# A change to a kernel

A Trainium2 kernel in Tile. Each change is traced through the code before it is run; then its result is given, and at the end why.

## The inputs

From the reference program:

~~~python
D_MODEL = 1024
BATCH = 1
SEQ = 512
DEPTH = 1
GRID_W = 64
N_Q_HEADS = 16
N_KV_HEADS = 4
HEAD_DIM = 64
ROPE_THETA = 10000.0
Q_BLOCK = 128
SSD_EXPAND = 2
D_INNER = SSD_EXPAND * D_MODEL
SSD_HEAD_DIM = 64
N_SSD_HEADS = D_INNER // SSD_HEAD_DIM
N_SSD_GROUPS = 4
D_STATE = 128
D_CONV = 5
CHUNK = 128
D_FF = 4 * D_MODEL
EPS = 1e-6
ATTN_Q_DIM = N_Q_HEADS * HEAD_DIM
ATTN_KV_DIM = N_KV_HEADS * HEAD_DIM
CONV_DIM = D_INNER + 2 * N_SSD_GROUPS * D_STATE
D_IN_PROJ = ATTN_Q_DIM + 2 * ATTN_KV_DIM + CONV_DIM + D_INNER + 2 * N_SSD_HEADS + 2 * D_MODEL
DEPTH_2 = 2
N_A = max(1, DEPTH_2 // 2)
N_B = DEPTH_2 - N_A
D_RNN = 1280
RNN_BLOCKS = 10
RNN_BW = D_RNN // RNN_BLOCKS
CONV_WIDTH = 4
LRU_C = 8.0
N_HEADS = 8
QK_NOPE = 128
QK_ROPE = 64
V_DIM = 128
KV_RANK = 256
Q_RANK = 384
ATTN_SCALE = (QK_NOPE + QK_ROPE) ** -0.5
_drawn_inputs = setup_inputs
def setup_inputs(seed=0):
    out = dict(first_inputs(seed))
    for name, value in second_inputs(seed + 1).items():
        if name != "x":
            out[name + "_2"] = value
    return out
def setup_inputs(seed=0):
    import zlib
    import numpy as np
    out = dict(_drawn_inputs(seed))
    spreads = {}
    factors = {'norm1_w': 8.0,
     'norm2_w': 5.822,
     'q_norm_w': 8.0,
     'k_norm_w': 8.0,
     'conv_b': 8.0,
     'ssd_D': 8.0,
     'ssd_norm_w': 8.0,
     'norm_a_2': 4.027,
     'b_rg_2': 8.0,
     'b_ig_2': 8.0,
     'norm_kv_2': 8.0,
     'kv_norm_2': 8.0,
     'norm_b_2': 8.0,
     'q_norm_2': 8.0,
     'final_norm_2': 2.839}
    for name, (base, spread) in spreads.items():
        noise = np.random.default_rng([zlib.crc32(name.encode()), seed]).standard_normal(out[name].shape)
        drawn = base * np.exp(spread * noise) if base else spread * noise
        out[name] = __import__('jax').numpy.asarray(drawn.astype(out[name].dtype))
    for name, factor in factors.items():
        out[name] = (out[name] * factor).astype(out[name].dtype)
    return out
~~~

## The kernel

This version passes the check below. Parts that the changes do not touch are left out, as marked.

~~~python
from contextlib import ExitStack, contextmanager
import concourse.bass as bass
import concourse.tile as tile
from concourse import mybir
F32 = mybir.dt.float32
F32R = mybir.dt.float32r
AF = mybir.ActivationFunctionType
ALU = mybir.AluOpType
AX = mybir.AxisListType
PSUM = bass.MemoryType.PSUM
T = 512
NT = 4
# ... lines 13 to 27 stand in the diff
        self.stack = []
        self.lo_n = 0
    @contextmanager
    def phase(self, nt=0, nbig=0, side="left"):
        i = self.nm("p")
        with ExitStack() as st:
            def pool(n, bufs):
                return st.enter_context(self.tc.tile_pool(name=n + i, bufs=bufs, side=side, reuse_waits="tile"))
            p = {"sm": pool("sm", 2), "c": pool("c", 1)}
            if nt:
                p["t"] = pool("t", nt)
            if nbig:
                p["big"] = pool("big", nbig)
            self.stack.append(p)
            yield
            self.stack.remove(p)
    def pool(self, k):
        return next(p[k] for p in reversed(self.stack) if k in p)
    def nm(self, s):
        self.n += 1
        return f"{s}{self.n}"
    def c(self, shape, name, dt=F32):
        return self.pool("c").tile(shape, dt, name=name, tag=name)
    def t(self, name="t", dt=F32, shape=(128, 512)):
        return self.pool("t").tile(list(shape), dt, tag="t", name=self.nm(name))
    def big(self, name, dt=F32):
        return self.pool("big").tile([128, 8, 512], dt, tag="big", name=self.nm(name))
    def ps(self, shape=(128, 512), name="px"):
        return self.px.tile(list(shape), F32, tag="px", name=self.nm(name))
    def pm(self, shape=(128, 512), name="pm"):
        return self.mm.tile(list(shape), F32, tag="mm", name=self.nm(name))
    def small(self, shape, tag, dt=F32, bufs=2):
        return self.pool("sm").tile(list(shape), dt, tag=tag, name=self.nm(tag), bufs=bufs)
    def dump(self, name, ap):
        if name in self.dbg:
            self.nc.sync.dma_start(out=self.dbg[name], in_=ap)
    def weight(self, ap):
        nc = self.nc
        n = 1
        for s in ap.shape[1:]:
            n *= s
        raw = self.wr.tile([128, 1024], F32, tag="wr", name=self.nm("wr"))
        hi = self.wh.tile([128, 1024], F32R, tag="wh", name=self.nm("wh"))
        lo = self.wl.tile([128, 1024], F32R, tag="wl", name=self.nm("wl"))
        v = [x[:, :n].rearrange("p (k m) -> p k m", k=ap.shape[1]) for x in (raw, hi, lo)]
        nc.sync.dma_start(out=v[0], in_=ap)
        nc.scalar.copy(out=hi[:, :n], in_=raw[:, :n])
        self.lo_n += 1
        eng = nc.gpsimd if self.lo_n % 3 == 0 else nc.vector
        eng.tensor_tensor(out=lo[:, :n], in0=raw[:, :n], in1=r32(hi[:, :n]), op=ALU.subtract)
        return v[1], v[2]
    def split(self, hi, lo, src, eng=None):
        self.nc.scalar.copy(out=hi, in_=src)
        (eng or self.nc.vector).tensor_tensor(out=lo, in0=src, in1=r32(hi), op=ALU.subtract)
    def mm3(self, out, lh, ll, rh, rl, start, stop):
        m = self.nc.tensor.matmul
# ... lines 84 to 106 stand in the diff
    def gemm_tm(self, blocks, lhs, evac, n):
        for b, blk in enumerate(blocks):
            pss = [self.pm() for _ in range(NT)]
            tot = sum(ap.shape[1] for ap in blk)
            k0 = 0
            for ap in blk:
                wh, wl = self.weight(ap)
                for t in range(NT):
                    for kk in range(ap.shape[1]):
                        lh, ll = lhs(k0 + kk)
                        s = slice(t * 128, t * 128 + 128)
                        self.mm3(pss[t][:, :n], lh[:, s], ll[:, s], wh[:, kk], wl[:, kk],
                                 k0 + kk == 0, k0 + kk == tot - 1)
                k0 += ap.shape[1]
# ... lines 121 to 137 stand in the diff
        x = self.c(shape, name + "_s")
        (eng or self.nc.sync).dma_start(out=x, in_=self.a[name] if src is None else src)
        return x
    def mod_tiles(self, js):
        nc = self.nc
        for j in js:
            w = self.wr.tile([128, 1024], F32, tag="wr", name=self.nm("wada"))
            nc.sync.dma_start(out=w, in_=self.a["w_ada"][j])
            nc.vector.scalar_tensor_tensor(out=w, in0=w, scalar=1.0, in1=self.cs, op0=ALU.mult,
                                           op1=ALU.mult, accum_out=self.modc[:, j:j + 1])
    def transpose_norm(self, xt, rs, outs):
        nc = self.nc
        for t in range(NT):
# ... lines 151 to 153 left out
            for kg in range(2):
                p = self.ps((128, 4, 128), "pt")
                for k in range(4):
                    kk = kg * 4 + k
# ... lines 158 to 167 left out
    def token_stats(self, x, t, dst, d=1024):
        nc = self.nc
        j = self.small([128, 1024], "xn")
        ss = self.small([128, 1], "ss", bufs=4)
        nc.scalar.activation(out=j, in_=x, func=AF.Square, accum_out=ss)
        self.rstd(ss, d, None, out=dst)
# ... lines 174 to 179 left out
        nc.vector.reciprocal(out=z, in_=z)
# ... lines 181 to 189 left out
        self.modc = self.c([128, 48], "modc")
        self.bada = self.load("b_ada", [128, 48])
        self.n1 = self.load("norm1_w", [128, 8])
        self.n2 = self.load("norm2_w", [128, 8])
    def block1_start(self):
# ... lines 195 to 198 left out
        th = self.small([128, 1024], "xn")
        nc.scalar.activation(out=th, in_=cb, func=AF.Tanh, scale=0.5)
        nc.vector.scalar_tensor_tensor(out=self.cs, in0=th, scalar=1.0, in1=cb, op0=ALU.add, op1=ALU.mult)
        nc.vector.tensor_scalar(out=self.cs, in0=self.cs, scalar1=0.5, scalar2=None, op0=ALU.mult)
    def mod_cols(self, j0, n):
        s = slice(j0, j0 + n)
# ... lines 205 to 226 stand in the diff
        nc, a = self.nc, self.a
        self.convw = self.load("conv_w", [128, 24, 5])
        self.convb = self.load("conv_b", [128, 24])
        for x in (self.convw, self.convb):
# ... lines 231 to 234 left out
        acol = self.load("A_log", [128, 1])
        nc.scalar.activation(out=acol, in_=acol, func=AF.Exp)
# ... lines 237 to 243 stand in the diff
        nc.vector.tensor_copy(out=self.sel, in_=sel0)
        self.csb = self.c([128, 512], "csb", F32R)
        self.tk1 = self.c([128, 4, 128], "tk1")
        self.tk2 = self.c([128, 4, 128], "tk2")
        self.dcy = self.c([128, 2, 64], "dcy")
        def evac(m, ps):
            x = self.t("dtx")
            nc.scalar.activation(out=x, in_=ps, func=AF.Identity, bias=dtb)
            dt = self.t("dt")
            self.softplus(dt, x, [self.t("sp"), self.t("sp"), self.t("sp")])
            av = self.t("av")
            nc.vector.tensor_scalar(out=av, in0=dt, scalar1=acol, scalar2=None, op0=ALU.mult)
# ... lines 256 to 262 stand in the diff
                nc.vector.tensor_copy(out=cs[p:p + 32], in_=inc[p:p + 32])
                nc.vector.memset(cs[p + 32:p + 64, :, 0:1], 0.0)
                nc.vector.tensor_copy(out=cs[p + 32:p + 64, :, 1:128], in_=inc[p + 32:p + 64, :, 0:127])
# ... lines 266 to 282 left out
            for src, dst in ((dv, self.tk1), (t2, self.tk2)):
                p = self.ps((128, 4, 128))
                for c in range(4):
                    nc.tensor.transpose(out=p[:, c], in_=src[:, c], identity=self.ident)
                nc.scalar.copy(out=dst, in_=p)
            p = self.ps((128, 2, 64))
            for c in (1, 2):
# ... lines 290 to 321 stand in the diff
                nc.tensor.transpose(out=p[:, c], in_=xsT[i][:, c * 128:c * 128 + 128], identity=self.ident)
            nc.scalar.copy(out=xtm[:, :, i * 128:i * 128 + 128], in_=p)
        Btm = self.t("Btm", shape=(128, 4, 128))
        p = self.ps((128, 4, 128))
# ... lines 326 to 331 stand in the diff
            nc.tensor.matmul(p[:, c], lhsT=BT[:, s], rhs=CT[:, s], start=True, stop=True)
        cb = []
        for i in range(2):
# ... lines 335 to 361 stand in the diff
                eo = hb(self.tk2[:, cc, 64 + o:64 + o + 8])
                if cc in seen:
                    y = self.t("yo")
                    nc.vector.tensor_tensor(out=v8(y), in0=v8(p), in1=eo, op=ALU.mult)
                    nc.gpsimd.tensor_tensor(out=yoff[:, cc], in0=yoff[:, cc], in1=y, op=ALU.add)
# ... lines 367 to 379 stand in the diff
                h = g * 8 + j * 2 + hh
                pf = self.ps((128, 4, 128), "pf")
                pg = self.ps((128, 4, 128), "pg")
                for p, s in ((pf, h), (pg, 32 + h)):
                    nc.tensor.matmul(p.rearrange("p c l -> p (c l)"), lhsT=self.sel[:, s:s + 1].to_broadcast([128, 128]),
# ... lines 385 to 387 left out
                for c in range(4):
                    k = self.tk1[:, c]
                    nc.scalar.activation(out=e[:, c], in_=pg[:, c], func=AF.Identity, scale=-1.0,
                                         bias=k[:, 32 + h:33 + h])
                    nc.vector.scalar_tensor_tensor(out=e[:, c], in0=pf[:, c], scalar=k[:, h:h + 1], in1=e[:, c],
                                                   op0=ALU.subtract, op1=ALU.min)
                    nc.scalar.activation(out=w[:, c], in_=cb[1][:, c], func=AF.Identity, scale=k[:, 96 + h:97 + h])
                    nc.vector.scalar_tensor_tensor(out=w[:, c], in0=cb[0][:, c], scalar=k[:, 64 + h:65 + h],
                                                   in1=w[:, c], op0=ALU.mult, op1=ALU.add)
# ... lines 397 to 402 stand in the diff
                nc.tensor.matmul(y[:, s], lhsT=yoff[:, c, j * 128:j * 128 + 128], rhs=self.ident, start=True,
                                 stop=False, skip_group_check=True)
                for hh in range(2):
                    nc.tensor.matmul(y[64 * hh:64 * hh + 64, s], lhsT=xtm[:, c, (j * 2 + hh) * 64:(j * 2 + hh) * 64 + 64],
                                     rhs=Ms[hh][:, c], start=False, stop=True, skip_group_check=True)
            i = g * 4 + j
# ... lines 409 to 460 stand in the diff
        nc.vector.tensor_reduce(out=nmax, in_=p, axis=AX.X, op=ALU.max, negate=True)
        e = self.t("pr")
        s = self.small([128, 1], "psum", bufs=4)
        nc.scalar.activation(out=e[:, :n], in_=p, func=AF.Exp, bias=nmax, accum_out=s)
        nc.vector.reciprocal(out=s, in_=s)
        if half:
            nc.vector.tensor_scalar(out=e[:, :n], in0=e[:, :n], scalar1=s, scalar2=0.5, op0=ALU.mult, op1=ALU.mult)
# ... lines 468 to 478 stand in the diff
            A = self.c([128, 4, 64], nme + "A")
            B = self.c([128, 4, 64], nme + "B")
            for o, src, i in ((A, cos, 0), (B, sin, 1)):
# ... lines 482 to 570 stand in the diff
                self.split(mh[:, m], ml[:, m], th)
            self.gemm_cm([[a["w_attn_out"][m]]], lambda k: (oh[:, k], ol[:, k]), evac)
# ... lines 573 to 586 left out
    def residual_setup(self):
        nc, a = self.nc, self.a
        xb = self.big("x")
        xv = xb.rearrange("p a b -> p (a b)").rearrange("p (t d) -> p t d", t=NT)
        for t in range(NT):
            nc.sync.dma_start(out=xv[:, t], in_=a["x"][t])
        self.xv = xv
# ... lines 594 to 604 left out
    def mlp(self):
        nc, a, xv = self.nc, self.a, self.xv
        rs = self.c([128, NT], "rs2")
# ... lines 608 to 612 left out
        hh, hl = self.big("h2", F32R), self.big("h2", F32R)
        self.transpose_norm(lambda t: xv[:, t], lambda t: rs[:, t:t + 1], [(g2, self.modc[:, 24:32], hh, hl)])
        for ch in range(4):
            rt = []
            def evac(m, ps):
                r = self.t("r")
                nc.scalar.activation(out=r, in_=ps, func=AF.Relu)
                nc.gpsimd.tensor_tensor(out=r, in0=r, in1=r, op=ALU.mult)
                hi, lo = self.t("rh", F32R), self.t("rl", F32R)
                self.split(hi, lo, r)
                rt.append((hi, lo))
            self.gemm_cm([[a["w_mlp1"][ch * 8 + m]] for m in range(8)], lambda k: (hh[:, k], hl[:, k]), evac,
                         halves=4 if ch == 0 else 0)
# ... lines 626 to 628 left out
    def rglru(self):
        nc, a = self.nc, self.a
        xv = self.xv
        rs = self.c([128, NT], "rsa")
# ... lines 633 to 635 left out
        hh, hl = self.big("ha", F32R), self.big("ha", F32R)
# ... lines 637 to 650 left out
        nc.vector.tensor_scalar(out=spn, in0=sp, scalar1=-4.0, scalar2=None, op0=ALU.mult)
        rhs = lambda k: (hh[:, k], hl[:, k])
# ... lines 653 to 658 stand in the diff
                def evac(m, ps):
                    pad = self.pool("sm").tile([128, 516], F32, tag="pad", name=self.nm("pad"))
                    nc.gpsimd.memset(pad[:, 0:3], 0.0)
                    nc.scalar.copy(out=pad[:, 3:515], in_=ps)
                    nc.vector.tensor_scalar(out=xb, in0=pad[:, 0:512], scalar1=cw[:, i, 0:1], scalar2=col(cb),
                                            op0=ALU.mult, op1=ALU.add)
                    for j in range(1, 4):
                        nc.vector.scalar_tensor_tensor(out=xb, in0=pad[:, j:j + 512], scalar=cw[:, i, j:j + 1],
                                                       in1=xb, op0=ALU.mult, op1=ALU.add)
# ... lines 668 to 670 left out
                pr, pi = self.ps(), self.ps()
                nc.tensor.matmul(pr, lhsT=wg[:, 0], rhs=xb, start=True, stop=True)
                nc.tensor.matmul(pi, lhsT=wg[:, 1], rhs=xb, start=True, stop=True)
                th, ti, ty = self.t("thr"), self.t("thi"), self.t("ty")
                nc.scalar.activation(out=th, in_=pr, func=AF.Tanh, scale=0.5, bias=col(br))
                nc.scalar.activation(out=ti, in_=pi, func=AF.Tanh, scale=0.5, bias=col(bi))
                nc.scalar.activation(out=ty, in_=th, func=AF.Tanh, scale=col(spp), bias=col(spp))
# ... lines 678 to 686 stand in the diff
                    nc.scalar.activation(out=s, in_=ps, func=AF.Tanh, scale=0.5)
# ... lines 688 to 695 stand in the diff
                nc.vector.tensor_tensor(out=vv[j], in0=vv[j], in1=sg[j], op=ALU.mult)
                hi, lo = self.t("yh", F32R), self.t("yl", F32R)
                self.split(hi, lo, vv[j])
                yT.append((hi, lo))
# ... lines 700 to 704 left out
    def rope(self, dst_hi, dst_lo, src, cos, sin, nh):
# ... lines 706 to 708 left out
        m1 = self.t("rp", shape=(128, nh, 64))
        m2 = self.t("rp", shape=(128, nh, 64))
# ... lines 711 to 718 left out
    def mla_in(self):
        nc, a = self.nc, self.a
        xv = self.xv
        keep = self.stack[-2]["t"]
        def kt(name):
            return keep.tile([128, 512], F32R, tag="t", name=self.nm(name))
        rs = self.c([128, NT], "rsb")
# ... lines 726 to 733 left out
        kh, kl = self.big("hk", F32R), self.big("hk", F32R)
# ... lines 735 to 768 left out
        self.kr = []
# ... lines 770 to 786 left out
    def mla(self):
        nc, a, xv, ckT, cqT, kr = self.nc, self.a, self.xv, self.ckT, self.cqT, self.kr
# ... lines 789 to 796 left out
        for half in range(2):
# ... lines 798 to 817 left out
            for hh in range(4):
# ... lines 819 to 839 left out
                for kt in range(4):
# ... lines 841 to 845 left out
                    ph, pl = self.t("ph", F32R), self.t("pl", F32R)
# ... lines 847 to 864 left out
def emit(tc, a, out, dbg=None, stages=("b1", "b2")):
    with ExitStack() as ctx:
        b = Build(tc, ctx, a, out, dbg)
        tail = ctx.enter_context(ExitStack())
        with b.phase():
            b.setup()
            if "b1" in stages:
                b.mod_setup()
                with ExitStack() as A:
                    A.enter_context(b.phase(nbig=3))
                    b.block1_start()
# ... lines 876 to 893 stand in the diff
                    b.mh, b.ml = b.big("mh", F32R), b.big("ml", F32R)
                    b.merge()
# ... lines 896 to 900 left out
            else:
                tail.enter_context(b.phase(nbig=1, side="right"))
                xb = b.big("x")
# ... lines 904 to 953 left out
    ws = i["w_ssd_out"][0].reshape(4, 4, 128, 4, 2, 128)
# ... lines 955 to 988 left out
    th = f(10000.0)
# ... lines 990 to 1014 left out
~~~

## The check

Each version is built for the chip and then run in the instruction-level simulator with its race detector on. The run must end, and the outputs must be finite and agree with the reference within bounds. A version can fail by a data race, a semaphore race, a deadlock, NaN or inf, wrong values, a read of memory that it has not written, or a refusal by the build. The simulator fills memory that was never written with NaN and refuses most reads of bytes that still belong to an earlier tile. Tile gives a tile its slot at its first write; tiles of one tag take their slots in the order in which the code first writes them, while other ready work may be reordered; a deadlock over slots is found when the kernel is built.

## Change 1, to the kernel above

~~~diff
--- before.py
+++ after.py
@@ -13,15 +13,18 @@
 EPS = 1e-6
 SCALE_B = (128 + 64) ** -0.5
 NEG = -1.0e30
+WB = 3
+NSSD = 34
+NATT = 21
 def r32(ap):
     return ap.bitcast(F32)
 class Build:
     def __init__(self, tc, ctx, a, out, dbg=None):
         self.tc, self.nc, self.a, self.out, self.dbg = tc, tc.nc, a, out, dbg or {}
         enter = ctx.enter_context
-        self.wr = enter(tc.tile_pool(name="wr", bufs=4))
-        self.wh = enter(tc.tile_pool(name="wh", bufs=4))
-        self.wl = enter(tc.tile_pool(name="wl", bufs=4))
+        self.wr = enter(tc.tile_pool(name="wr", bufs=WB))
+        self.wh = enter(tc.tile_pool(name="wh", bufs=WB))
+        self.wl = enter(tc.tile_pool(name="wl", bufs=WB))
         self.mm = enter(tc.tile_pool(name="mm", bufs=4, space=PSUM))
         self.px = enter(tc.tile_pool(name="px", bufs=4, space=PSUM))
         self.n = 0
@@ -84,23 +87,28 @@
         m(out, lhsT=lh, rhs=rh, start=start, stop=False)
         m(out, lhsT=lh, rhs=rl, start=False, stop=False)
         m(out, lhsT=ll, rhs=rh, start=False, stop=stop)
-    def gemm_cm(self, blocks, rhs, evac, halves=0):
+    def gemm_cm(self, blocks, rhs, evac, halves=0, kouter=0):
         m = 0
         while m < len(blocks):
-            n = min(halves, len(blocks) - m) if m == 0 and halves else 1
+            n = min(halves or kouter, len(blocks)) if m == 0 and (halves or kouter) else 1
             pss = [self.pm() for _ in range(n)]
-            ws = [[self.weight(ap) for ap in blocks[m + i]] for i in range(n)]
-            cuts = [(0, 256), (256, 512)] if n > 1 else [(0, 512)]
+            ws = []
+            for i in range(n):
+                w = []
+                for ap in blocks[m + i]:
+                    wh, wl = self.weight(ap)
+                    w += [(wh[:, kk], wl[:, kk]) for kk in range(ap.shape[1])]
+                ws.append(w)
+            kt = len(ws[0])
+            cuts = [(0, 256), (256, 512)] if n > 1 and halves else [(0, 512)]
+            ks = [[k] for k in range(kt)] if n > 1 and kouter else [range(kt)]
             for c0, c1 in cuts:
-                for i in range(n):
-                    k = 0
-                    tot = sum(ap.shape[1] for ap in blocks[m + i])
-                    for (wh, wl), ap in zip(ws[i], blocks[m + i]):
-                        for kk in range(ap.shape[1]):
+                for kr in ks:
+                    for i in range(n):
+                        for k in kr:
                             rh, rl = rhs(k)
-                            self.mm3(pss[i][:, c0:c1], wh[:, kk], wl[:, kk], rh[:, c0:c1], rl[:, c0:c1],
-                                     k == 0, k == tot - 1)
-                            k += 1
+                            self.mm3(pss[i][:, c0:c1], ws[i][k][0], ws[i][k][1], rh[:, c0:c1], rl[:, c0:c1],
+                                     k == 0, k == kt - 1)
             for i in range(n):
                 evac(m + i, pss[i])
             m += n
@@ -121,17 +129,19 @@
                 if k0 == tot:
                     for t in range(NT):
                         evac(b, t, pss[t][:, :n])
-    def rstd(self, ss, d, tag, out=None, bias=None):
-        nc = self.nc
-        shape = list(ss.shape)
-        r = self.small(shape, tag) if out is None else out
-        nc.scalar.activation(out=r, in_=ss, func=AF.Sqrt, scale=1.0 / d, bias=self.eps)
-        nc.vector.reciprocal(out=r, in_=r)
+    def rstd(self, ss, d, tag, out=None):
+        g = self.nc.gpsimd
+        r = self.small(list(ss.shape), tag) if out is None else out
+        g.tensor_scalar(out=r, in0=ss, scalar1=1.0 / d, scalar2=EPS, op0=ALU.mult, op1=ALU.add)
+        g.tensor_tensor(out=r, in0=r, in1=self.mhalf.to_broadcast(list(ss.shape)) if len(ss.shape) == 2 else
+                        self.mhalf.unsqueeze(2).to_broadcast(list(ss.shape)), op=ALU.pow)
         return r
     def setup(self):
         nc, a = self.nc, self.a
         self.eps = self.c([128, 1], "eps")
         nc.vector.memset(self.eps, EPS)
+        self.mhalf = self.c([128, 1], "mhalf")
+        nc.vector.memset(self.mhalf, -0.5)
         self.ident = self.c([128, 128], "ident")
         nc.sync.dma_start(out=self.ident, in_=a["k_ident"])
     def load(self, name, shape, src=None, eng=None):
@@ -205,22 +215,31 @@
         self.nc.vector.tensor_tensor(out=self.modc[:, s], in0=self.modc[:, s], in1=self.bada[:, s], op=ALU.add)
     def norm1(self):
         nc, a = self.nc, self.a
+        rs = self.c([128, NT], "rs1")
         xb = self.big("x")
         xv = xb.rearrange("p a b -> p (a b)").rearrange("p (t d) -> p t d", t=NT)
-        rs = self.c([128, NT], "rs1")
         for t in range(NT):
             nc.sync.dma_start(out=xv[:, t], in_=a["x"][t])
+        for t in range(NT):
             self.token_stats(xv[:, t], t, rs[:, t:t + 1])
-        js = []
+            nc.vector.tensor_scalar(out=xv[:, t], in0=xv[:, t], scalar1=rs[:, t:t + 1], scalar2=None, op0=ALU.mult)
+        self.g1 = self.c([128, 8], "g1")
         for k in range(8):
-            js += [8 + k, k]
-        self.mod_tiles(js)
-        self.mod_cols(0, 16)
-        self.g1 = self.c([128, 8], "g1")
-        nc.vector.scalar_tensor_tensor(out=self.g1, in0=self.modc[:, 8:16], scalar=1.0, in1=self.n1,
-                                       op0=ALU.add, op1=ALU.mult)
-        self.transpose_norm(lambda t: xv[:, t], lambda t: rs[:, t:t + 1],
-                            [(self.g1, self.modc[:, 0:8], self.hh, self.hl)])
+            p = self.ps()
+            for t in range(NT):
+                nc.tensor.transpose(out=p[:, t * 128:t * 128 + 128], in_=xv[:, t, k * 128:k * 128 + 128],
+                                    identity=self.ident)
+            xt = self.t("xt")
+            nc.scalar.copy(out=xt, in_=p)
+            self.mod_tiles([8 + k, k])
+            j = slice(k, k + 9, 8)
+            nc.vector.tensor_tensor(out=self.modc[:, j], in0=self.modc[:, j], in1=self.bada[:, j], op=ALU.add)
+            g = self.g1[:, k:k + 1]
+            nc.vector.scalar_tensor_tensor(out=g, in0=self.modc[:, 8 + k:9 + k], scalar=1.0, in1=self.n1[:, k:k + 1],
+                                           op0=ALU.add, op1=ALU.mult)
+            nc.vector.tensor_scalar(out=xt, in0=xt, scalar1=g, scalar2=self.modc[:, k:k + 1], op0=ALU.mult,
+                                    op1=ALU.add)
+            self.split(self.hh[:, k], self.hl[:, k], xt, eng=nc.gpsimd)
     def h(self, k):
         return self.hh[:, k], self.hl[:, k]
     def ssd_setup(self):
@@ -237,7 +256,7 @@
         nc.vector.tensor_scalar(out=acol, in0=acol, scalar1=-1.0, scalar2=None, op0=ALU.mult)
         sgn = self.load("k_sgn", [128, 1])
         self.tri = self.load("k_tri", [128, 2, 128])
-        self.ones = self.c([128, 512], "ones")
+        self.ones = self.c([128, 128], "ones")
         nc.vector.memset(self.ones, 1.0)
         sel0 = self.load("k_sel", [128, 64])
         self.sel = self.c([128, 64], "sel", F32R)
@@ -256,7 +275,7 @@
             inc = self.t("inc", shape=(128, 4, 128))
             for c in range(4):
                 s = slice(c * 128, c * 128 + 128)
-                nc.vector.tensor_tensor_scan(out=inc[:, c], data0=self.ones[:, s], data1=av[:, s], initial=0.0,
+                nc.vector.tensor_tensor_scan(out=inc[:, c], data0=self.ones, data1=av[:, s], initial=0.0,
                                              op0=ALU.mult, op1=ALU.add)
             cs = self.t("csx", shape=(128, 4, 128))
             for p in (0, 64):
@@ -290,32 +309,53 @@
                 nc.tensor.matmul(p[:, c - 1], lhsT=e4[:, c:c + 1].to_broadcast([128, 128]),
                                  rhs=self.ident[:, 0:64], start=True, stop=True)
             nc.scalar.copy(out=self.dcy, in_=p)
-        self.gemm_cm([[a["w_dt"][0]]], self.h, evac)
-        self.dump("tk1", self.tk1)
-        self.dump("tk2", self.tk2)
-    def ssd_group(self, g):
-        nc, a = self.nc, self.a
-        tiles = [g * 4 + i for i in range(4)] + [16 + g, 20 + g]
-        res = []
-        def conv(m, ps):
-            m = tiles[m]
-            pad = self.pool("sm").tile([128, 516], F32, tag="pad", name=self.nm("pad"))
-            nc.gpsimd.memset(pad[:, 0:2], 0.0)
-            nc.gpsimd.memset(pad[:, 514:516], 0.0)
-            nc.scalar.copy(out=pad[:, 2:514], in_=ps)
-            acc = self.t("acc")
-            nc.vector.tensor_scalar(out=acc, in0=pad[:, 0:512], scalar1=self.convw[:, m, 0:1],
-                                    scalar2=self.convb[:, m:m + 1], op0=ALU.mult, op1=ALU.add)
-            for j in range(1, 5):
-                nc.vector.scalar_tensor_tensor(out=acc, in0=pad[:, j:j + 512], scalar=self.convw[:, m, j:j + 1],
-                                               in1=acc, op0=ALU.mult, op1=ALU.add)
-            th = self.t("th")
-            nc.scalar.activation(out=th, in_=acc, func=AF.Tanh)
-            nc.vector.scalar_tensor_tensor(out=th, in0=th, scalar=1.0, in1=acc, op0=ALU.add, op1=ALU.mult)
-            res.append(th)
-        self.gemm_cm([[a["w_xbc"][m]] for m in tiles], self.h, conv)
-        xsT, BT, CT = res[:4], res[4], res[5]
-        xtm = self.pool("sm").tile([128, 4, 512], F32, tag="m8", name=self.nm("xtm"), bufs=3)
+        self.dt_product = lambda: self.gemm_cm([[a["w_dt"][0]]], self.h, evac)
+    def conv(self, m, ps):
+        nc = self.nc
+        pad = self.pool("sm").tile([128, 516], F32, tag="pad", name=self.nm("pad"))
+        nc.gpsimd.memset(pad[:, 0:2], 0.0)
+        nc.gpsimd.memset(pad[:, 514:516], 0.0)
+        nc.scalar.copy(out=pad[:, 2:514], in_=ps)
+        acc = self.t("acc")
+        nc.vector.tensor_scalar(out=acc, in0=pad[:, 0:512], scalar1=self.convw[:, m, 0:1],
+                                scalar2=self.convb[:, m:m + 1], op0=ALU.mult, op1=ALU.add)
+        for j in range(1, 5):
+            nc.vector.scalar_tensor_tensor(out=acc, in0=pad[:, j:j + 512], scalar=self.convw[:, m, j:j + 1],
+                                           in1=acc, op0=ALU.mult, op1=ALU.add)
+        th = self.t("th")
+        nc.scalar.activation(out=th, in_=acc, func=AF.Tanh)
+        nc.vector.scalar_tensor_tensor(out=th, in0=th, scalar=1.0, in1=acc, op0=ALU.add, op1=ALU.mult)
+        return th
+    def xbc(self, g, i, kouter=0):
+        tiles = [g * 4 + k for k in range(4)] + [16 + g, 20 + g]
+        i = i if isinstance(i, list) else [i]
+        self.gemm_cm([[self.a["w_xbc"][tiles[k]]] for k in i], self.h,
+                     lambda m, ps: self.xb[g].append(self.conv(tiles[i[m]], ps)), kouter=kouter)
+    def z(self, g, j):
+        nc = self.nc
+        def evac(m, ps):
+            th = self.t("zt")
+            nc.scalar.activation(out=th, in_=ps, func=AF.Tanh, scale=0.5)
+            nc.vector.scalar_tensor_tensor(out=th, in0=th, scalar=1.0, in1=ps, op0=ALU.add, op1=ALU.mult)
+            self.zt[g, j] = th
+        self.gemm_cm([[self.a["w_z"][g * 4 + j]]], self.h, evac)
+    def ssd_out(self, g, mp):
+        nc = self.nc
+        wh, wl = self.weight(self.a["w_ssd_out"][g * 4 + mp])
+        for mi in range(2):
+            ps = self.pm()
+            for k in range(4):
+                hi, lo = self.ssdT[g][k]
+                self.mm3(ps, wh[:, mi * 4 + k], wl[:, mi * 4 + k], hi, lo, k == 0, k == 3)
+            dst = self.accS[:, mp * 2 + mi]
+            if g == 0:
+                nc.scalar.copy(out=dst, in_=ps)
+            else:
+                nc.vector.tensor_tensor(out=dst, in0=dst, in1=ps, op=ALU.add)
+    def ssd_core(self, g):
+        nc = self.nc
+        xsT, BT, CT = self.xb[g][:4], self.xb[g][4], self.xb[g][5]
+        xtm = self.pool("sm").tile([128, 4, 512], F32, tag="xtm", name=self.nm("xtm"), bufs=1)
         for i in range(4):
             p = self.ps((128, 4, 128))
             for c in range(4):
@@ -326,6 +366,7 @@
         for c in range(4):
             nc.tensor.transpose(out=p[:, c], in_=BT[:, c * 128:c * 128 + 128], identity=self.ident)
         nc.scalar.copy(out=Btm, in_=p)
+        yield
         p = self.ps((128, 4, 128))
         for c in range(4):
             s = slice(c * 128, c * 128 + 128)
@@ -335,27 +376,29 @@
             x = self.t("cb", shape=(128, 4, 128))
             nc.vector.tensor_tensor(out=x, in0=p, in1=self.tri[:, i:i + 1].to_broadcast([128, 4, 128]), op=ALU.mult)
             cb.append(x)
-        yoff = self.pool("sm").tile([128, 4, 512], F32, tag="m8", name=self.nm("yoff"), bufs=3)
+        yoff = self.pool("sm").tile([128, 4, 512], F32, tag="yoff", name=self.nm("yoff"), bufs=1)
         def hb(ap):
             return ap.unsqueeze(2).to_broadcast([128, 8, 64])
         def v8(ap):
             return ap.rearrange("p (h d) -> p h d", h=8)
         seen = set()
-        for d, order in ((0, (0, 1, 2)), (1, (3, 2, 1))):
-            prev = None
-            for c in order:
+        prev = {}
+        for step in range(3):
+            for d in range(2):
+                c = step if d == 0 else 3 - step
                 xw = self.t("xw")
                 o = 32 * d + g * 8
                 nc.vector.tensor_tensor(out=v8(xw), in0=v8(xtm[:, c]), in1=hb(self.tk2[:, c, o:o + 8]), op=ALU.mult)
                 p = self.ps()
                 nc.tensor.matmul(p, lhsT=Btm[:, c], rhs=xw, start=True, stop=True)
                 st = self.t("st")
-                if prev is None:
+                if step == 0:
                     nc.scalar.copy(out=st, in_=p)
                 else:
-                    nc.vector.tensor_tensor(out=v8(st), in0=v8(prev), in1=hb(self.dcy[:, c - 1, o:o + 8]), op=ALU.mult)
+                    nc.gpsimd.tensor_tensor(out=v8(st), in0=v8(prev[d]), in1=hb(self.dcy[:, c - 1, o:o + 8]),
+                                            op=ALU.mult)
                     nc.vector.tensor_tensor(out=st, in0=st, in1=p, op=ALU.add)
-                prev = st
+                prev[d] = st
                 cc = c + 1 if d == 0 else c - 1
                 p = self.ps()
                 nc.tensor.matmul(p, lhsT=CT[:, cc * 128:cc * 128 + 128], rhs=st, start=True, stop=True)
@@ -367,13 +410,8 @@
                 else:
                     nc.vector.tensor_tensor(out=v8(yoff[:, cc]), in0=v8(p), in1=eo, op=ALU.mult)
                     seen.add(cc)
-        zt = {}
-        def zevac(m, ps):
-            th = self.t("zt")
-            nc.scalar.activation(out=th, in_=ps, func=AF.Tanh, scale=0.5)
-            nc.vector.scalar_tensor_tensor(out=th, in0=th, scalar=1.0, in1=ps, op0=ALU.add, op1=ALU.mult)
-            zt[m] = th
-        ssdT = []
+                yield
+        out = self.ssdT[g] = []
         for j in range(4):
             Ms = []
             for hh in range(2):
@@ -397,6 +435,7 @@
                 nc.scalar.activation(out=e, in_=e, func=AF.Exp)
                 nc.gpsimd.tensor_tensor(out=e, in0=e, in1=w, op=ALU.mult)
                 Ms.append(e)
+            yield
             y = self.ps()
             for c in range(4):
                 s = slice(c * 128, c * 128 + 128)
@@ -409,52 +448,67 @@
             yd = self.t("yd")
             nc.vector.scalar_tensor_tensor(out=yd, in0=xsT[j], scalar=self.ssdD[:, i:i + 1], in1=y, op0=ALU.mult,
                                            op1=ALU.add)
-            self.gemm_cm([[a["w_z"][i]]], self.h, lambda m, ps: zevac(j, ps))
-            nc.vector.scalar_tensor_tensor(out=yd, in0=yd, scalar=0.5, in1=zt[j], op0=ALU.mult, op1=ALU.mult)
-            sq = self.t("sq")
+            nc.vector.scalar_tensor_tensor(out=yd, in0=yd, scalar=0.5, in1=self.zt.pop((g, j)), op0=ALU.mult,
+                                           op1=ALU.mult)
             if i == 0:
                 nc.scalar.activation(out=self.ssacc, in_=yd, func=AF.Square)
             else:
+                sq = self.t("sq")
                 nc.scalar.activation(out=sq, in_=yd, func=AF.Square)
                 nc.gpsimd.tensor_tensor(out=self.ssacc, in0=self.ssacc, in1=sq, op=ALU.add)
             hi, lo = self.t("yh", F32R), self.t("yl", F32R)
             nw = self.ssdn[:, i:i + 1]
             nc.scalar.activation(out=hi, in_=yd, func=AF.Identity, scale=nw)
             nc.vector.scalar_tensor_tensor(out=lo, in0=yd, scalar=nw, in1=r32(hi), op0=ALU.mult, op1=ALU.subtract)
-            ssdT.append((hi, lo))
-            if "yssd" in self.dbg:
-                nc.sync.dma_start(out=self.dbg["yssd"][:, i], in_=yd)
+            out.append((hi, lo))
+            yield
+    def ssd(self):
+        nc, a = self.nc, self.a
+        self.ssacc = self.c([128, 512], "ssacc")
+        self.xb = [[] for _ in range(4)]
+        self.zt, self.ssdT = {}, {}
+        self.xbc(0, [0, 1, 2, 3], kouter=4)
+        self.dt_product()
+        self.xbc(0, [4, 5])
+        gts = []
+        for g in range(4):
+            fill = []
+            so = [lambda mp=mp: self.ssd_out(g - 1, mp) for mp in range(4)] if g else []
+            zs = [lambda j=j: self.z(g, j) for j in range(4)]
+            if g < 3:
+                xs = [lambda i=i: self.xbc(g + 1, i) for i in range(6)]
+            else:
+                xs = [lambda m=m: self.gate_tile(8 + m, gts) for m in range(6)]
+            fill = so + [xs[0], zs[0], xs[1], zs[1], xs[2], zs[2], xs[3], zs[3], xs[4], xs[5]]
+            core = list(range(15))
+            n = 0
+            for step, _ in enumerate(self.ssd_core(g)):
+                while n < len(fill) and n * 13 <= (step + 1) * len(fill):
+                    fill[n]()
+                    n += 1
+            while n < len(fill):
+                fill[n]()
+                n += 1
+        for m in range(6, 8):
+            self.gate_tile(8 + m, gts)
         for mp in range(4):
-            wh, wl = self.weight(a["w_ssd_out"][g * 4 + mp])
-            for mi in range(2):
-                ps = self.pm()
-                for k in range(4):
-                    self.mm3(ps, wh[:, mi * 4 + k], wl[:, mi * 4 + k], ssdT[k][0], ssdT[k][1], k == 0, k == 3)
-                dst = self.accS[:, mp * 2 + mi]
-                if g == 0:
-                    nc.scalar.copy(out=dst, in_=ps)
-                else:
-                    nc.vector.tensor_tensor(out=dst, in0=dst, in1=ps, op=ALU.add)
-    def ssd(self):
-        nc, a = self.nc, self.a
-        self.ssacc = self.c([128, 512], "ssacc")
-        for g in range(4):
-            self.ssd_group(g)
-            self.mod_tiles(list(range(16 + 8 * g, 24 + 8 * g)))
-        self.mod_cols(16, 32)
+            self.ssd_out(3, mp)
         R = self.t("R")
         p = self.ps()
-        nc.tensor.matmul(p, lhsT=self.ones[:, 0:128], rhs=self.ssacc, start=True, stop=True)
+        nc.tensor.matmul(p, lhsT=self.ones, rhs=self.ssacc, start=True, stop=True)
         nc.scalar.activation(out=R, in_=p, func=AF.Sqrt, scale=1.0 / 2048, bias=self.eps)
         nc.vector.reciprocal(out=R, in_=R)
         acc = self.accS
-        def evac(m, ps):
-            th = self.t("gt")
-            nc.scalar.activation(out=th, in_=ps, func=AF.Tanh, scale=0.5)
-            nc.vector.scalar_tensor_tensor(out=acc[:, m], in0=th, scalar=1.0, in1=acc[:, m], op0=ALU.add, op1=ALU.mult)
+        for m in range(8):
             nc.gpsimd.tensor_tensor(out=acc[:, m], in0=acc[:, m], in1=R, op=ALU.mult)
-        self.gemm_cm([[a["w_gate"][8 + m]] for m in range(8)], self.h, evac)
+            nc.vector.scalar_tensor_tensor(out=acc[:, m], in0=gts[m], scalar=1.0, in1=acc[:, m], op0=ALU.add,
+                                           op1=ALU.mult)
         self.dump("accS", acc)
+    def gate_tile(self, m, out, t=None):
+        th = (t or self.t)("gt")
+        self.gemm_cm([[self.a["w_gate"][m]]], self.h,
+                     lambda i, ps: self.nc.scalar.activation(out=th, in_=ps, func=AF.Tanh, scale=0.5))
+        out.append(th)
     def softmax_tile(self, p, n, half=False):
         nc = self.nc
         nmax = self.small([128, 1], "nmax", bufs=4)
@@ -468,11 +522,11 @@
         else:
             nc.vector.tensor_scalar(out=e[:, :n], in0=e[:, :n], scalar1=s, scalar2=None, op0=ALU.mult)
         return e
-    def attention(self):
+    def attn_tables(self):
         nc, a = self.nc, self.a
         cos = self.load("k_cos1", [128, 4, 64])
         sin = self.load("k_sin1", [128, 4, 64])
-        tab = {}
+        self.tab = {}
         for nme in ("q", "k"):
             w = self.c([128, 2, 64], nme + "nw")
             nc.sync.dma_start(out=w, in_=a[nme + "_norm_w"].unsqueeze(0).to_broadcast([128, 2, 64]))
@@ -482,89 +536,117 @@
                 nc.vector.tensor_tensor(out=o, in0=src, in1=w[:, i:i + 1].to_broadcast([128, 4, 64]), op=ALU.mult)
                 if nme == "q":
                     nc.vector.tensor_scalar(out=o, in0=o, scalar1=0.125, scalar2=None, op0=ALU.mult)
-            tab[nme] = (A, B)
-        oh, ol = self.oh, self.ol
-        for g in range(4):
-            qkv = self.pool("sm").tile([128, 4, 384], F32, tag="qkv", name=self.nm("qkv"), bufs=2)
-            self.gemm_tm([[a["w_qkv"][g, i] for i in range(4)]], self.h,
-                         lambda b, t, ps: nc.scalar.copy(out=qkv[:, t], in_=ps), 384)
-            ss = self.small([128, 4, 5], "ss5")
+            self.tab[nme] = (A, B)
+    def qkv(self, g):
+        nc, a = self.nc, self.a
+        qkv = self.pool("sm").tile([128, 4, 384], F32, tag="qkv", name=self.nm("qkv"), bufs=1)
+        self.gemm_tm([[a["w_qkv"][g, i] for i in range(4)]], self.h,
+                     lambda b, t, ps: nc.scalar.copy(out=qkv[:, t], in_=ps), 384)
+        yield
+        ss = self.small([128, 4, 5], "ss5")
+        for t in range(NT):
+            sq = self.small([128, 320], "sq", bufs=1)
+            nc.scalar.activation(out=sq, in_=qkv[:, t, 0:320], func=AF.Square)
+            nc.vector.tensor_reduce(out=ss[:, t], in_=sq.rearrange("p (h d) -> p h d", h=5), axis=AX.X, op=ALU.add)
+        rs = self.rstd(ss, 64, "rs5")
+        vv = self.t("v", F32R, (128, 4, 128))
+        self.split(vv[:, :, 0:64], vv[:, :, 64:128], qkv[:, :, 320:384])
+        for t in range(NT):
+            xq = qkv[:, t, 0:320].rearrange("p (h d) -> p h d", h=5)
+            nc.vector.tensor_tensor(out=xq, in0=xq, in1=rs[:, t].unsqueeze(2).to_broadcast([128, 5, 64]),
+                                    op=ALU.mult)
+        yield
+        def stack(st):
+            p = self.ps()
             for t in range(NT):
-                sq = self.small([128, 320], "sq")
-                nc.scalar.activation(out=sq, in_=qkv[:, t, 0:320], func=AF.Square)
-                nc.vector.tensor_reduce(out=ss[:, t], in_=sq.rearrange("p (h d) -> p h d", h=5), axis=AX.X, op=ALU.add)
-            rs = self.rstd(ss, 64, "rs5")
-            vv = self.t("v", F32R, (128, 4, 128))
-            self.split(vv[:, :, 0:64], vv[:, :, 64:128], qkv[:, :, 320:384])
-            stk, kst = [], []
+                nc.tensor.transpose(out=p[:, t * 128:t * 128 + 128], in_=r32(st[:, t]), identity=self.ident)
+            q = self.t("stk", F32R)
+            nc.scalar.copy(out=q, in_=p)
+            return q
+        stk, kst = [], []
+        for h in (4, 0, 1, 2, 3):
+            A, B = self.tab["k" if h == 4 else "q"]
+            m1 = self.small([128, 4, 64], "m1", bufs=2)
+            m2 = self.small([128, 4, 64], "m2", bufs=2)
+            x = qkv[:, :, h * 64:h * 64 + 64]
+            x5 = x.rearrange("p t (f r e) -> p t f r e", f=2, r=2)
+            B5 = B.rearrange("p t (f r e) -> p t f r e", f=2, r=2)
+            o5 = m2.rearrange("p t (f r e) -> p t f r e", f=2, r=2)
+            nc.vector.tensor_tensor(out=m1, in0=x, in1=A, op=ALU.mult)
+            for r in range(2):
+                nc.vector.tensor_tensor(out=o5[:, :, :, r], in0=x5[:, :, :, 1 - r], in1=B5[:, :, :, r], op=ALU.mult)
+            nc.vector.tensor_tensor(out=m1, in0=m1, in1=m2, op=ALU.add)
+            st = self.t("st", F32R, (128, 4, 128))
+            if h < 4:
+                self.split(st[:, :, 0:64], st[:, :, 64:128], m1)
+                stk.append(stack(st))
+            else:
+                sl = self.t("st", F32R, (128, 4, 128))
+                self.split(st[:, :, 0:64], sl[:, :, 0:64], m1)
+                for x in (st, sl):
+                    nc.scalar.copy(out=x[:, :, 64:128], in_=r32(x[:, :, 0:64]))
+                    kst.append(stack(x))
+            yield
+        self.qk[g] = (stk, kst, vv)
+    def heads(self, g):
+        nc = self.nc
+        stk, (kh, kl), vv = self.qk.pop(g)
+        def scores(h):
+            pr = []
             for t in range(NT):
-                xq = qkv[:, t, 0:320].rearrange("p (h d) -> p h d", h=5)
-                nc.vector.tensor_tensor(out=xq, in0=xq, in1=rs[:, t].unsqueeze(2).to_broadcast([128, 5, 64]),
-                                        op=ALU.mult)
-            def stack(st):
+                p = self.ps()
+                s = slice(t * 128, t * 128 + 128)
+                nc.tensor.matmul(p, lhsT=stk[h][:, s], rhs=kh, start=True, stop=False)
+                nc.tensor.matmul(p, lhsT=stk[h][:, s], rhs=kl, start=False, stop=True)
+                pr.append(self.softmax_tile(p, 512))
+            return pr
+        nxt = scores(0)
+        yield
+        for h in range(4):
+            pr = nxt
+            if h < 3:
+                nxt = scores(h + 1)
+                yield
+            po = self.ps()
+            for kt in range(4):
                 p = self.ps()
                 for t in range(NT):
-                    nc.tensor.transpose(out=p[:, t * 128:t * 128 + 128], in_=r32(st[:, t]), identity=self.ident)
-                q = self.t("stk", F32R)
-                nc.scalar.copy(out=q, in_=p)
-                return q
-            for h in (4, 0, 1, 2, 3):
-                A, B = tab["k" if h == 4 else "q"]
-                m1 = self.small([128, 4, 64], "m1", bufs=3)
-                m2 = self.small([128, 4, 64], "m2", bufs=3)
-                x = qkv[:, :, h * 64:h * 64 + 64]
-                x5 = x.rearrange("p t (f r e) -> p t f r e", f=2, r=2)
-                B5 = B.rearrange("p t (f r e) -> p t f r e", f=2, r=2)
-                o5 = m2.rearrange("p t (f r e) -> p t f r e", f=2, r=2)
-                nc.vector.tensor_tensor(out=m1, in0=x, in1=A, op=ALU.mult)
-                for r in range(2):
-                    nc.vector.tensor_tensor(out=o5[:, :, :, r], in0=x5[:, :, :, 1 - r], in1=B5[:, :, :, r], op=ALU.mult)
-                nc.vector.tensor_tensor(out=m1, in0=m1, in1=m2, op=ALU.add)
-                st = self.t("st", F32R, (128, 4, 128))
-                if h < 4:
-                    self.split(st[:, :, 0:64], st[:, :, 64:128], m1)
-                    stk.append(stack(st))
+                    nc.tensor.transpose(out=p[:, t * 128:t * 128 + 128], in_=pr[t][:, kt * 128:kt * 128 + 128],
+                                        identity=self.ident)
+                ph, pl = self.t("ph", F32R), self.t("pl", F32R)
+                self.split(ph, pl, p)
+                nc.tensor.matmul(po, lhsT=vv[:, kt], rhs=ph, start=kt == 0, stop=False)
+                nc.tensor.matmul(po, lhsT=vv[:, kt], rhs=pl, start=False, stop=kt == 3)
+            if h % 2 == 0:
+                of = self.t("of")
+            d = slice(64 * (h % 2), 64 * (h % 2) + 64)
+            e = slice(64 * (1 - h % 2), 64 * (1 - h % 2) + 64)
+            nc.scalar.copy(out=of[d], in_=po[e])
+            nc.vector.tensor_tensor(out=of[d], in0=of[d], in1=po[d], op=ALU.add)
+            if h % 2 == 1:
+                m = g * 2 + h // 2
+                self.split(self.oh[:, m], self.ol[:, m], of)
+            yield
+    def attention(self, gt):
+        self.attn_tables()
+        self.qk = {}
+        self.gts = []
+        for _ in self.qkv(0):
+            pass
+        for g in range(4):
+            nxt = self.qkv(g + 1) if g < 3 else iter(())
+            for k, _ in enumerate(self.heads(g)):
+                if k in (2, 4):
+                    self.gate_tile(len(self.gts), self.gts, gt)
                 else:
-                    sl = self.t("st", F32R, (128, 4, 128))
-                    self.split(st[:, :, 0:64], sl[:, :, 0:64], m1)
-                    for x in (st, sl):
-                        nc.scalar.copy(out=x[:, :, 64:128], in_=r32(x[:, :, 0:64]))
-                        kst.append(stack(x))
-            kh, kl = kst
-            for h in range(4):
-                pr = []
-                for t in range(NT):
-                    p = self.ps()
-                    s = slice(t * 128, t * 128 + 128)
-                    nc.tensor.matmul(p, lhsT=stk[h][:, s], rhs=kh, start=True, stop=False)
-                    nc.tensor.matmul(p, lhsT=stk[h][:, s], rhs=kl, start=False, stop=True)
-                    pr.append(self.softmax_tile(p, 512))
-                po = self.ps()
-                for kt in range(4):
-                    p = self.ps()
-                    for t in range(NT):
-                        nc.tensor.transpose(out=p[:, t * 128:t * 128 + 128], in_=pr[t][:, kt * 128:kt * 128 + 128],
-                                            identity=self.ident)
-                    ph, pl = self.t("ph", F32R), self.t("pl", F32R)
-                    self.split(ph, pl, p)
-                    nc.tensor.matmul(po, lhsT=vv[:, kt], rhs=ph, start=kt == 0, stop=False)
-                    nc.tensor.matmul(po, lhsT=vv[:, kt], rhs=pl, start=False, stop=kt == 3)
-                if h % 2 == 0:
-                    of = self.t("of")
-                d = slice(64 * (h % 2), 64 * (h % 2) + 64)
-                e = slice(64 * (1 - h % 2), 64 * (1 - h % 2) + 64)
-                nc.scalar.copy(out=of[d], in_=po[e])
-                nc.vector.tensor_tensor(out=of[d], in0=of[d], in1=po[d], op=ALU.add)
-                if h % 2 == 1:
-                    m = g * 2 + h // 2
-                    self.split(oh[:, m], ol[:, m], of)
+                    next(nxt, None)
+            for _ in nxt:
+                pass
     def merge(self):
         nc, a = self.nc, self.a
         oh, ol, acc, mh, ml = self.oh, self.ol, self.accS, self.mh, self.ml
         for m in range(8):
-            th = self.t("gt")
-            self.gemm_cm([[a["w_gate"][m]]], self.h,
-                         lambda i, ps: nc.scalar.activation(out=th, in_=ps, func=AF.Tanh, scale=0.5))
+            th = self.gts[m]
             def evac(i, ps):
                 nc.vector.scalar_tensor_tensor(out=th, in0=th, scalar=1.0, in1=ps, op0=ALU.add, op1=ALU.mult)
                 nc.vector.tensor_tensor(out=th, in0=th, in1=acc[:, m], op=ALU.add)
@@ -653,6 +735,7 @@
         yT = []
         for i0 in range(0, 10, 5):
             av, vv, ib, sg = [], [], [], []
+            v5 = self.pool("sm").tile([128, 5, 512], F32, tag="v5", name=self.nm("v5"), bufs=1)
             for i in range(i0, i0 + 5):
                 col = lambda x: x[:, i:i + 1]
                 xb = self.t("xb")
@@ -678,9 +761,9 @@
                 nc.scalar.activation(out=th, in_=th, func=AF.Exp, scale=col(spn), bias=col(spn))
                 nc.vector.scalar_tensor_tensor(out=ti, in0=ti, scalar=1.0, in1=xb, op0=ALU.add, op1=ALU.mult)
                 nc.gpsimd.tensor_tensor(out=xb, in0=th, in1=th, op=ALU.mult)
-                nc.vector.scalar_tensor_tensor(out=ty, in0=xb, scalar=1.0, in1=ty, op0=ALU.add, op1=ALU.mult)
+                nc.vector.scalar_tensor_tensor(out=v5[:, i - i0], in0=xb, scalar=1.0, in1=ty, op0=ALU.add, op1=ALU.mult)
                 av.append(th)
-                vv.append(ty)
+                vv.append(v5[:, i - i0])
                 ib.append(ti)
                 s = self.t("sg")
                 def gevac(m, ps):
@@ -688,8 +771,7 @@
                     nc.vector.scalar_tensor_tensor(out=s, in0=s, scalar=1.0, in1=ps, op0=ALU.add, op1=ALU.mult)
                 self.gemm_cm([[a["w_in_a"][10 + i]]], rhs, gevac)
                 sg.append(s)
-            for j in range(5):
-                nc.scalar.activation(out=vv[j], in_=vv[j], func=AF.Sqrt, scale=1.0 / 16.0)
+            nc.scalar.activation(out=v5, in_=v5, func=AF.Sqrt, scale=1.0 / 16.0)
             for j in range(5):
                 nc.vector.tensor_tensor(out=vv[j], in0=vv[j], in1=ib[j], op=ALU.mult)
                 nc.vector.tensor_tensor_scan(out=vv[j], data0=av[j], data1=vv[j], initial=0.0, op0=ALU.mult, op1=ALU.add)
@@ -876,18 +958,21 @@
                     b.hh, b.hl, b.accS = b.big("hh", F32R), b.big("hl", F32R), b.big("accS")
                     with b.phase(nt=8, nbig=1):
                         b.norm1()
-                    with b.phase(nt=28):
+                    with b.phase(nt=NSSD):
                         b.ssd_setup()
                         b.ssd()
                     O = A.enter_context(ExitStack())
-                    O.enter_context(b.phase(nbig=2))
+                    O.enter_context(b.phase(nbig=2, nt=8))
                     b.oh, b.ol = b.big("oh", F32R), b.big("ol", F32R)
-                    with b.phase(nt=19):
-                        b.attention()
+                    gt = lambda n, p=b.pool("t"): p.tile([128, 512], F32, tag="t", name=b.nm(n))
+                    with b.phase(nt=NATT):
+                        b.attention(gt)
                     tail.enter_context(b.phase(nbig=1, side="right"))
                     b.residual_setup()
                     G = ExitStack()
-                    G.enter_context(b.phase(nt=5, side="right"))
+                    G.enter_context(b.phase(nt=3, side="right"))
+                    b.mod_tiles(list(range(16, 48)))
+                    b.mod_cols(16, 32)
                     b.gate_rows()
                     M = ExitStack()
                     M.enter_context(b.phase(nbig=2, side="right"))
~~~

### Trace

1. Hunks in order.
- Constants: `WB = 3`, `NSSD = 34`, `NATT = 21`. Pools `wr`, `wh`, `wl` go from 4 to 3 slots.
- `gemm_cm` flattens weights into (block, k) pairs and gains `kouter`.
- `rstd` moves to gpsimd with `ALU.pow`. `setup` adds `mhalf`.
- `norm1` scales `xv` in place and works per k, using `px`, tag `t` and `modc` columns.
- `ones` shrinks to [128,128], and `dt_product` is deferred.
- `ssd_group` is split into `conv`, `xbc`, `z`, `ssd_out` and the generator `ssd_core`. `xtm` and `yoff` get one slot each.
- `ssd` interleaves a `fill` list with the generator, and `gate_tile` is added.
- Attention becomes the generators `qkv` and `heads`. Gate tiles go to an outer 8-slot pool and `merge` reads `self.gts`.
- `rglru` gains `v5`. `emit` changes nt values and moves `mod_tiles(16..47)` after attention.

2. Weight slots. `xbc(0, [0, 1, 2, 3], kouter=4)` calls `weight` for four blocks before any matmul, and `wh` has 3 slots. Does block 3 wait for ever? Its `wh` write needs one of the three held tiles released, for instance block 0's, that is, after block 0's k=7.
- In code order k=0 of block 3 precedes k=1 of block 0. However, block 0's k=1..7 needs only `ws[0]`, `rhs(k)` and `pss[0]`, none of which involves block 3.
- Tile holds first writes of a tag in order but lets other ready work move, so block 0 can run k=0..7, release its slot and let block 3 load. Blocks 1 and 2 are equally independent.
- `halves=4` in `mlp` behaves alike: block 0's second cut depends only on `pss[0]`'s first cut. In each order the `mm` tiles are first written 0,1,2,3 into 4 slots.
- No cycle exists in the dependencies; progress does rest on that reordering.

3. Accumulation under `kouter`. Do four open groups clear each other's bits? The PSUM page of the Trainium skill limits a `first_mm` clear to one 2 KiB bank, and each `pss[i]` of 512 fp32 is a whole bank. `k == 0` and `k == kt - 1` bracket each group. Sums are correct.

4. `rstd`. `ss` and `r` come from `small` in the printed callers, hence SBUF, which gpsimd may read. `[128,1]` takes the first broadcast. `[128,4,5]` takes `unsqueeze(2)` to [128,1,1], then [128,4,5]. `(ss/d+EPS)**-0.5` equals the old sqrt and reciprocal. `mhalf` is memset in `setup`, before any caller. The Trainium skill does not say whether gpsimd takes pow; this stays a small risk. The other callers' lines are left out.

5. `norm1`. `slice(k, k+9, 8)` names k and k+8; k=0 gives 0,8, k=3 gives 3,11 and k=7 gives 7,15. Each column gets its bias once, after both `accum_out` writes. `xv` is multiplied by `rs` before transposing, and the eight slices of each row cover 1024. Does the scaled `xv` leak into the residual? No, because `residual_setup` reloads `a["x"]`. Gpsimd's split reads `xt` and `hh`, both SBUF.

6. `ones`. The scan uses `data0=self.ones` of width 128 against `inc[:, c]` of width 128. The R matmul takes [128,128] as lhsT. The shapes agree.

7. Fill schedule: is `zt` ready at `pop((g, j))`? The generator yields 15 times: 0 for Btm, 1–6 for states, then 7,9,11,13 just before each pop's section.
- For g=0, len=10: z0..z3 sit at n=1,3,5,7, and 91 ≤ 10(step+1) gives step 9 for z3, before 13. z0 runs at step 1.
- For g≥1, len=14: z at n=5,7,9,11 runs at steps 4,6,8,10, before 7,9,11,13.
- `ssd_out(g-1)` takes n=0..3 at steps 0,0,1,2.
- Lambdas reading `g` run inside the same iteration, and the trailing `while` flushes the rest. For g=3, gates 0..5 and then 6,7 make eight entries of `gts`.
- `xb[g]` receives indices 0..5 in order for every g. The keys exist when popped.

8. State loop.
- Step 0 writes `yoff` 1 and 2. Step 1 adds to 2 and 1. Step 2 writes 3 and 0. All four chunks are written before being read.
- `dcy[:, c - 1]` is used only for c=1,2, thus 0 or 1. `prev[d]` is separate per direction.
- The gpsimd multiply reads `prev` and `dcy`, both SBUF; the PSUM add stays on vector.

9. Slots in the SSD phase. Group 1 starts with `xb` 6 and `ssdT` 8. Btm, two cb, two prev, `xw`, a new `st` and `yo` bring about 20. At j=3: one xsT, two cb, one z, six `ssdT`, six next `xb`, two Ms and one `w` give 19, and `yd`, `sq`, `hi`, `lo` stay under 25. Group 3 swaps next `xb` for gates. The dt product carries only four extra tiles against six extra slots. Does `xtm` with one slot stall? Group g's last read precedes group g+1's first write in code, so it merely serialises.

10. Attention.
- `heads` yields k=0..7. Gates run at k=2 and 4, twice per group, so eight in all. The other six call `next(nxt)`, and `for _ in nxt` finishes `qkv`, setting `self.qk[g+1]` before `heads(g+1)` pops it.
- The busiest point is k=3: stk 1, kh/kl 2, vv 1, pr 8, vv' 1, `of` 1, two st and two kst make 18. Then ph and pl come after st is freed, 18 again, under 21.
- `po` is first written after its first `p`; its four `px` slots hold po and rotating p. One `qkv` slot suffices since `qkv(g)` ends before `qkv(g+1)` writes.

11. Gate tiles. `gt` binds `b.pool("t")` at a moment when O's phase is the innermost with `t`, giving eight slots for eight tiles, live until `merge`. That phase encloses the attention phase, so the data survives. `merge` takes `self.gts[m]`, made from `w_gate[m]`; `ssd` used `8 + m`. The pairing is unchanged. What `gate_rows` needs of three slots is left out.

12. Moved `mod_tiles`. Columns 16–47 are filled and biased just before `gate_rows`; nothing printed in `ssd` or attention reads them. `modc` lies in the outer phase. The creation line of `cs` is left out, but `block1_start` fills it under phase A, still open here.

13. `v5`. Each of five slices is written by `scalar_tensor_tensor` before the single Sqrt over [128,5,512]. The second trip's first write waits for the first trip's readers, which need nothing from the second.

14. Space. SSD: −12 weights, +12 tiles, −8 for `m8`, −1.5 for `ones` (KiB). Attention: −12, +16, +4, −6, −1.25, −2. Merge: −12, +16, −4. `rglru`: +10, −12. None grows by more than the slot of `mhalf`.

15. Weighing. No certain fault was found. The riskiest new access is the fourth `wh` write under three slots, closed by the matmul on `ws[i][k]` depending on its own block alone. Residual risks: that reordering first (deadlock), then pow on gpsimd and the unseen `gate_rows`. The forecast is a pass.

Verdict before the run: it passes the check (chance of passing: 77 in 100).

### Result

The version passed the check.

## Why change 1 passed

A near version deadlocked:

~~~text
DeadlockException: Deadlock detected!
Tile ph957_5105 (needed by I-5107, InstTensorCopy from kernel.py::83) is waiting for a slot of tag 't' of pool 'tp798' (bufs=17); all of that tag's slots are held by of925_5014, pr886_4878, pr890_4888, pr894_4898, pr898_4908, pr936_5048, pr940_5058, pr944_5068, pr948_5078, stk828_4630, stk830_4638, stk850_4702, stk931_5033, stk933_5041, stk954_5097, v822_4607, v906_4929.
Tile m11106_5679 (needed by I-5681, InstTensorTensor from kernel.py::575) is waiting for a slot of tag 'm1' of pool 'smp798' (bufs=3); all of that tag's slots are held by m11013_5301, m1968_5148, m1989_5204.
[cut]
~~~

From that version to this one:

~~~diff
--- before.py
+++ after.py
@@ -16,5 +16,5 @@
 WB = 3
 NSSD = 34
-NATT = 17
+NATT = 21
 def r32(ap):
     return ap.bitcast(F32)
@@ -540,5 +540,5 @@
     def qkv(self, g):
         nc, a = self.nc, self.a
-        qkv = self.pool("sm").tile([128, 4, 384], F32, tag="qkv", name=self.nm("qkv"), bufs=2)
+        qkv = self.pool("sm").tile([128, 4, 384], F32, tag="qkv", name=self.nm("qkv"), bufs=1)
         self.gemm_tm([[a["w_qkv"][g, i] for i in range(4)]], self.h,
                      lambda b, t, ps: nc.scalar.copy(out=qkv[:, t], in_=ps), 384)
@@ -546,5 +546,5 @@
         ss = self.small([128, 4, 5], "ss5")
         for t in range(NT):
-            sq = self.small([128, 320], "sq")
+            sq = self.small([128, 320], "sq", bufs=1)
             nc.scalar.activation(out=sq, in_=qkv[:, t, 0:320], func=AF.Square)
             nc.vector.tensor_reduce(out=ss[:, t], in_=sq.rearrange("p (h d) -> p h d", h=5), axis=AX.X, op=ALU.add)
@@ -567,6 +567,6 @@
         for h in (4, 0, 1, 2, 3):
             A, B = self.tab["k" if h == 4 else "q"]
-            m1 = self.small([128, 4, 64], "m1", bufs=3)
-            m2 = self.small([128, 4, 64], "m2", bufs=3)
+            m1 = self.small([128, 4, 64], "m1", bufs=2)
+            m2 = self.small([128, 4, 64], "m2", bufs=2)
             x = qkv[:, :, h * 64:h * 64 + 64]
             x5 = x.rearrange("p t (f r e) -> p t f r e", f=2, r=2)
@@ -636,10 +636,9 @@
         for g in range(4):
             nxt = self.qkv(g + 1) if g < 3 else iter(())
-            k = 0
-            for _ in self.heads(g):
-                next(nxt, None)
-                if k % 4 == 1:
+            for k, _ in enumerate(self.heads(g)):
+                if k in (2, 4):
                     self.gate_tile(len(self.gts), self.gts, gt)
-                k += 1
+                else:
+                    next(nxt, None)
             for _ in nxt:
                 pass
~~~

The tight place is tag `t` in attention, where `heads(g)` runs alongside `qkv(g + 1)`.

The near version's message lists 17 holders for `NATT = 17`: `of925`, eight `pr`, six `stk` and two `v`. By naming order this is head 1's body at yield k=3. The `pr` belong to heads 1 and 2. `stk828` and `stk830` are likely the current `kh` and `kl`, `stk850` the query for head 3, `stk931` and `stk933` the next group's keys, and `stk954` its first query. Head 1's `pr` are freed only after the last transposes of its body; from `kt = 1` on these come behind `po`'s first write in tag `px`, that matmul reads `ph957`, and the last of them need the slot of the first `p`, which is held until a `pl` is written, so the demand is 19. The `m1` line is likely downstream: the passing version gives `m1` fewer slots.

Here `if k in (2, 4)` puts a gate where the near loop advanced `qkv`, so `stk954`'s counterpart is not yet made at k=3. The holders are 16, and `ph` and `pl` make 18, under `NATT = 21`. The 18 would exceed 17, so the slot count is the line that matters; the slower interleave adds margin (each edit alone not run). The smaller `qkv`, `sq`, `m1` and `m2` buffers free 9.25 KiB, against 8 KiB for four slots.

The deciding rule is that a slot is freed only after its last reader; the message lists the slots still held. The near version yielded no program, so nothing reached a chip.

The trace in hindsight. Step 10 decided it: its list at k=3 adds to 18 and compares that with 21, the same point at which the near version stuck. One statement in step 4 is false: in `token_stats`, a printed caller, `r` does not come from `small`, since `out=dst` passes a slice of `rs`, which `norm1` makes with `self.c`. That tile is in SBUF too, so the step's conclusion stands. 

Step 15 ranked the fourth `wh` write as the riskiest, while the near run shows attention's `t` slots to be tight; step 10 had closed that. The pass settles, for the builder and simulator, the reordering doubt in step 2, `pow` on gpsimd in step 4, and the three slots for `gate_rows` in step 11. Steps 4, 11 and 12 rest partly on left-out lines; step 9's "about 20" is an estimate, not a full count.

To carry over. When two generators that share a Tile tag are interleaved, count at each yield the tiles still awaiting readers, and add those the next body must write before any can be freed. Compare that sum with the tag's slots.
